# A change to a kernel

A Trainium2 kernel in raw Bass. Each change is traced through the code before it is run; then its result is given, and at the end why.

## The inputs

From the reference program:

~~~python
D_MODEL = 1024
BATCH = 1
SEQ = 256
DEPTH = 2
D_MIX = D_MODEL
W_GROUP = D_MIX // 4
HEAD_DIM = 64
ROT_DIM = HEAD_DIM // 4
ROPE_THETA = 500000.0
Q_BLOCK = 128
EPS = 1e-6
DSA_HEADS = W_GROUP // HEAD_DIM
IDX_HEADS = 8
IDX_DIM = 32
IDX_ROT = IDX_DIM // 4
DSA_TOPK = 256
NSA_HEADS = W_GROUP // HEAD_DIM
CMP_LEN = 32
CMP_STRIDE = 16
SLC_BLOCK = 64
SLC_TOPN = 16
WINDOW = 512
CONV_WIDTH = 3
POOL_GROUPS = 4
POOL_WINDOWS = (2, 4, 8, 16)
POOL_CH = W_GROUP // POOL_GROUPS
D_IN = sum(w for _, w in IN_SPLITS)
take_rows = jax.vmap(lambda a, i: a[i])
GRID_W = 64
CTX_LEN = 256
D_FF = 2816
GLA_HEADS = 4
GLA_DK = 64
GLA_DV = 128
GLA_QK = GLA_HEADS * GLA_DK
GLA_V = GLA_HEADS * GLA_DV
GLA_RANK = 16
GLA_TAU = 16.0
GLA_CHUNK = 64
MLA_HEADS = 4
MLA_D_NOPE = 128
MLA_D_ROPE = 64
MLA_D_V = 128
MLA_D_CQ = 384
MLA_D_CKV = 128
MLA_SCALE = (MLA_D_NOPE + MLA_D_ROPE) ** -0.5
NA_HEADS = 16
NA_HEAD_DIM = 64
NA_KH = 8
NA_KW = 16
ROPE_BASE = 10000.0
N_EVEN = (DEPTH + 1) // 2
def setup_inputs(seed=0):
    out = dict(first_inputs(seed))
    for name, value in second_inputs(seed + 1).items():
        if name != "x":
            out[name + "_2"] = value
    return out
def setup_inputs(seed=0):
    import zlib
    import numpy as np
    out = dict(_drawn_inputs(seed))
    spreads = {}
    factors = {'pe_cmp': 8.0,
     'gla_wg2_b_2': 2.948,
     'gla_norm_g_2': 8.0,
     'mla_q_norm_g_2': 8.0,
     'mla_kv_norm_g_2': 8.0,
     'na_rpb_2': 5.028}
    for name, (base, spread) in spreads.items():
        noise = np.random.default_rng([zlib.crc32(name.encode()), seed]).standard_normal(out[name].shape)
        drawn = base * np.exp(spread * noise) if base else spread * noise
        out[name] = __import__('jax').numpy.asarray(drawn.astype(out[name].dtype))
    for name, factor in factors.items():
        out[name] = (out[name] * factor).astype(out[name].dtype)
    return out
~~~

## The kernel

This version passes the check below. Parts that the changes do not touch are left out, as marked.

~~~python
from contextlib import ExitStack
import numpy as np
import concourse.bass as bass
from concourse import mybir
F32 = mybir.dt.float32
F32R = mybir.dt.float32r
ALU = mybir.AluOpType
ACT = mybir.ActivationFunctionType
AX = mybir.AxisListType.X
P = 128
D = 1024
KT = D // P
T = 256
DEPTH = 2
EPS = 1e-6
HD = 64
DFF = 2816
FH = DFF // P // 2
ALPHA = (2 * DEPTH) ** 0.25
TOPK = T // 4
NCMP = (T - 32) // 16 + 1
GC = 64
# ... lines 23 to 31 left out
GROUP = 12
# ... lines 33 to 39 left out
    after = {}
    for u in range(-1, 8):
        after[u] = []
# ... lines 43 to 64 left out
START, SIZE, KIND = {}, [], []
# ... lines 66 to 79 left out
FIRSTS = [START[n] for n in ("ffi100", "even", "ffi200", "ffi110", "odd", "ffi210")]
CHUNK_RING = 4
def chunk_steps():
    steps, n = {}, 0
    for m, names, per in ((0, ("ffi100", "ffo100", "ffi101"), 2), (2, ("ffi200", "ffo200", "ffi201"), 2), (3, ("ffi110", "ffo110", "ffi111"), 1)):
# ... lines 85 to 91 stand in the diff
CHUNK_STEPS, CHUNKS = chunk_steps()
CHUNKS_OF = {base: ns for steps in CHUNK_STEPS.values() for base, ns in steps}
CHUNKS_END = {m: steps[-1][1][-1] + 1 for m, steps in CHUNK_STEPS.items()}
# ... lines 95 to 100 left out
def columns(parts):
    at, o = {}, 0
    for name, n in parts:
        at[name] = (o, n)
        o += n
    return at, o
CONST, CONST_N = columns([("ident", P), ("ones", P), ("permA", P), ("permI", P), ("permM", P), ("pairsum", GROUP)])
# ... lines 108 to 112 left out
class Idx:
    def __init__(self, base, reg=None):
        self.base, self.reg = base, reg
    def __add__(self, n):
        return Idx(self.base + n, self.reg)
    @property
    def slot(self):
        return BANKED[self.base] % RING
    @property
    def turn(self):
        return BANKED[self.base] // RING
    @property
    def lent(self):
        return self.base - BANKED[self.base]
    @property
    def d(self):
        return BANKED[self.base]
    @property
    def par(self):
        return self.d % 2
    def count(self, per_group, at_zero):
        return at_zero if self.reg is None else self.reg * per_group + at_zero
def build(nc, a):
# ... lines 136 to 141 left out
    with ctx:
        base = [(nc.sbuf_base + 63) // 64 * 64]
# ... lines 144 to 154 left out
        X = fixed("X", [P, KT, 2 * T])
        xh = fixed("xh", [P, KT, 2 * T], F32R)
        xl = fixed("xl", [P, KT, 2 * T], F32R)
# ... lines 158 to 163 left out
        tiny = fixed("tiny", [P, 144])
# ... lines 165 to 177 left out
        def cst(name, tab=None, at=None):
            at, tab = at or CONST, tab or const
# ... lines 180 to 184 left out
        ident, ones = cst("ident"), cst("ones")
        PS = ctx.enter_context(nc.psum_tensor("PS", [P, 8, 512], F32))
# ... lines 187 to 190 left out
        drained = [sig("drained_even"), sig("drained_odd")]
# ... lines 192 to 238 left out
        def split_hi(act, i, n):
            act.wait_ge(slab_full[i.slot], i.count(16, 16 * (i.turn + 1)))
            if i.base >= FIRST_LEN:
                act.wait_ge(slab_used, i.count(4, i.base - 1))
            act.activation(high(i)[:, 0:n], raw[:, i.slot, 0:n], ACT.Copy).then_inc(hi_done, 1)
        def split_lo(eng, i, n, who="dve"):
            eng.wait_ge(hi_done, i.count(4, HI[i.base] + 1))
            eng.tensor_tensor(low(i)[:, 0:n], raw[:, i.slot, 0:n], high(i)[:, 0:n].bitcast(F32),
                              ALU.subtract).then_inc(lo_done[who], 1)
        def next_split(i):
            if i.base < FIRST_LEN - 1:
# ... lines 250 to 260 stand in the diff
            who = splitter(i.base)
            pe.wait_ge(lo_done[who], i.count(4, LO[who][i.base] + 1))
        def slab_begin(pe, i):
# ... lines 264 to 296 stand in the diff
                if s == 0:
                    pe.wait_ge(on["xm_lo"], ready + k + 1)
                for c in range(2):
                    o = (c * KT + k) * P
                    for g, (w, x) in enumerate(((high(j), xh), (high(j), xl), (low(j), xh))):
# ... lines 302 to 305 left out
        def token_major(pe, i, ntok, n, xhi, xlo, kts, krow=0):
# ... lines 307 to 314 left out
        def dense_one(pe, i, chunks=2, ready=None):
# ... lines 316 to 320 left out
        def bank(i):
# ... lines 322 to 327 left out
            def after(self, ins):
                self.n += 1
                ins.then_inc(self.sem, 1)
                self.eng.wait_ge(self.sem, self.n)
# ... lines 332 to 334 left out
        def inverse_root(ch, dve, out, ins):
            roots["dve"] += 1
            ins.then_inc(on["var_ready"], 1)
            dve.wait_ge(on["root_done"], roots["dve"])
            ch.after(dve.reciprocal(out, out))
        def act_root(act, out):
            roots["act"] += 1
            act.wait_ge(on["var_ready"], roots["act"])
            act.activation(out, out, ACT.Sqrt).then_inc(on["root_done"], 1)
        def bc(ap, n):
            return ap.unsqueeze(1).broadcast_to([ap.shape[0], n, ap.shape[1]])
        def bl(ap, n):
            return ap.unsqueeze(len(ap.shape)).broadcast_to(list(ap.shape) + [n])
# ... lines 348 to 354 left out
        ccol = lambda name: cst(name, c1, C1)
        def keys_of(u):
            kind, blk = UNITS[u]
# ... lines 358 to 364 stand in the diff
                    fnorm ftr fcopy fpv fhi flo qkv_ready""".split()
        on = {n: sig(n) for n in names}
        block = ctx.enter_context(nc.Block())
        STAGE_OF = {base: m for m, steps in CHUNK_STEPS.items() for base, _ in steps}
        ADA = ff["SQ"][:, :, :].rearrange("p (s a) n -> p s (a n)", s=CHUNK_RING)
        CBR = ff["CBR"]
        @block.sync
        def _(sp):
            def load_chunks(base):
                for n in CHUNKS_OF.get(base, ()):
                    m = STAGE_OF[base]
                    if n in (0, CHUNKS_END[0], CHUNKS_END[2]):
                        sp.wait_ge(on["xm_lo"], KT * (m + 1))
# ... lines 378 to 381 left out
            for name, n, f in RUNS:
                def load(i, k, name=name):
# ... lines 384 to 393 left out
                    src = a[name][bass.ds(k, 1)].rearrange("a p n -> p (a n)") if i.reg is not None else a[name][k]
                    f = SIZE[i.base]
                    sp.dma_start(raw[:, i.slot, 0:f], src[:, 0:f]).then_inc(slab_full[i.slot], 16)
# ... lines 397 to 405 left out
            sp.wait_ge(on["x_chunk"], KT * 7)
            sp.dma_start(a["out"], X[:, :, 0:T]).then_inc(out_stored, 16)
            sp.wait_ge(out_stored, 16)
        FFN_STAGES = {0: (0, 1, 0, 2 * T), 2: (0, 2, 6, 2 * T), 3: (1, 1, 0, 2 * T), 5: (1, 2, 6, T)}
        WIDTH = [2 * T, 2 * T, 2 * T, 2 * T, T, T]
        SQ, HF, SI, NRM, HH, HL = (ff[n] for n in ("SQ", "HF", "SI", "NRM", "HH", "HL"))
# ... lines 412 to 421 left out
        def last_slabs(m):
            if m in (1, 4):
                s0 = START["eout" if m == 1 else "oout"]
                return [(Idx(s0 + n), slice(2 * n, 2 * n + 2)) for n in range(4)]
            s0 = START["ffo{1}{0}1".format(*FFN_STAGES[m])]
            return [(Idx(s0 + k), slice(k, k + 1)) for k in range(KT)]
        EARLY = {m: 6 if m in (1, 4) else 7 for m in range(6)}
        SQUARES = np.cumsum([0] + [5 if m in (1, 4) else KT for m in range(6)]).tolist()
        def hidden_before(m, half):
            return ([0, 2, 3, 5].index(m) * 2 + half) * FH
        STAGES = [(0, 0), (0, 3), (0, 6), (1, 0), (1, 3), (1, 6)]
        def modulations(m):
            l, j = STAGES[m]
            for br in range(WIDTH[m - 1] // T if m else 1):
# ... lines 436 to 454 stand in the diff
            for k in range(KT):
                norm(k).then_inc(on["x_chunk"], 1)
                if m < 6:
                    if k:
                        take_rest(k - 1)
                    if k == 2:
# ... lines 461 to 468 stand in the diff
            if m < 6:
                take_rest(KT - 1)
        def last_pair(eng, i):
            for par in range(2):
                last = i.d - (i.d - par) % 2
                eng.wait_ge(drained[par], last // 2 + 1)
        def add_residual(dve, m, l, j, i, k, bank, inc):
            for br in range(WIDTH[m] // T):
                if i.reg is None:
                    xk, g = X[:, k, br * T:(br + 1) * T], mod[:, l, j, k, br:br + 1]
# ... lines 479 to 483 left out
            if inc:
                mm.then_inc(drained[i.par], 1)
            return mm
        def act_squares(act, m, i, chunks):
# ... lines 488 to 491 left out
            for part in late:
                if part.stop < chunks.stop:
                    act.wait_ge(on["x6_ready"], 1 if m == 1 else 2)
                else:
                    act.wait_ge(drained[i.par], i.d // 2 + 1)
                act.activation(SQ[:, part, 0:n], X[:, part, 0:n], ACT.Square).then_inc(on["ln_sq"], 1)
        def pool_stats(pool, ch, m, slabs):
            n = WIDTH[m]
            for s, (i, chunks) in enumerate(slabs[:-1]):
                for j, (src, sem, count) in enumerate(((X, drained[i.par], i.d // 2 + 1), (SQ, on["ln_sq"], SQUARES[m] + s + 1))):
                    pool.wait_ge(sem, count)
                    for k in range(chunks.start, chunks.stop):
                        if k == 0:
                            continue
                        ins = pool.tensor_tensor(NRM[:, j, 0:n], src[:, 0, 0:n] if k == 1 else NRM[:, j, 0:n], src[:, k, 0:n], ALU.add)
                        if k < EARLY[m] - 1:
# ... lines 508 to 563 stand in the diff
            dve_modulate(dve, m + 1, norm, centre)
        def conditions(act, n):
            act.wait_ge(cond_in, 16 * (n + 1))
            act.activation(CBR[:, :, :], CBR[:, :, :], ACT.Silu).then_inc(cond_ready, 1)
# ... lines 568 to 587 stand in the diff
                pe.wait_ge(on["ctx_lo"], 3)
            dense_pair(pe, Idx(FIRSTS[m]), n, KT * m)
            for k in range(2, FH):
                dense(pe, Idx(FIRSTS[m] + k), 2, KT, xh, xl, 0, n)
            for half in range(2):
# ... lines 593 to 600 stand in the diff
            return mod[:, :, :, :, :].rearrange("p l j k b -> p (l j k) b")[:, 24 * g:24 * g + 24, :]
        def mod_scales(dve, g):
            cols = mod_columns(g)
            mm = dve.tensor_scalar(cols[:, KT:2 * KT, :], cols[:, KT:2 * KT, :], 1.0, None, ALU.add)
            if g % 3 != 1:
                mm = dve.tensor_scalar(cols[:, 2 * KT:, :], cols[:, 2 * KT:, :], 0.5, None, ALU.mult)
            mm.then_inc(on["mod_final"], 1)
        def chunk_sums(dve, i):
            for n in CHUNKS_OF.get(i.base, ()):
# ... lines 610 to 614 left out
                at = mod_columns(1 + n // 24)[:, n % 24, :]
                for br in range(2):
                    mm = dve.tensor_tensor_reduce(out=NRM[:, 2 * br:2 * br + 2, :].rearrange("p a n -> p (a n)"), in0=ADA[:, n % CHUNK_RING, :],
                                                  in1=CBR[:, br, :], scale=1.0, scalar=0.0, op0=ALU.mult, op1=ALU.add, accum_out=at[:, br:br + 1])
# ... lines 619 to 629 stand in the diff
                        .then_inc(drained[i.par], 1)
                    dve.wait_ge(drained[i.par], i.count(2, i.d // 2 + 1))
                    if i.reg is None:
                        hh, hl = HH[:, k, 0:n], HL[:, k, 0:n]
                    else:
                        hh = HH[:, bass.ds(k, 1), 0:n].rearrange("p a t -> p (a t)")
                        hl = HL[:, bass.ds(k, 1), 0:n].rearrange("p a t -> p (a t)")
# ... lines 637 to 646 stand in the diff
                if half and m in CHUNKS_END:
                    dve.wait_ge(chunk_used, CHUNKS_END[m])
                    for g in {0: (1, 2), 2: (3, 4), 3: (5,)}[m]:
                        cols = mod_columns(g)
                        o = VEC["adab"][0] + 24 * g
                        ch.after(dve.tensor_tensor(cols, cols, bl(vec[:, o:o + 24], 2), ALU.add))
                        mod_scales(dve, g)
                steps_of(f"ffo{f}{l}{half}", down)
# ... lines 655 to 660 left out
        def pe_attend(pe, units, na, f0, g0, q_ap, k_ap, v_ap, pr, ptm):
# ... lines 662 to 680 left out
            def output(u):
# ... lines 682 to 687 left out
                rows = slice((h % 2) * HD, (h % 2) * HD + HD) if na else slice(0, P)
# ... lines 689 to 700 left out
        def act_attend(act, units, na, f0, g0, scale, pr, ptm, chunk0):
            ends = groups(units, na)
            def exp(u):
# ... lines 704 to 707 left out
                act.activation(pr[:, u % 2, 0:k1 - k0], PS[:, u % 2, 0:k1 - k0], ACT.Exp, scale=scale,
                               bias=tiny[:, u % 2:u % 2 + 1], accum_out=tiny[:, 2 + u % 2:3 + u % 2]).then_inc(on["fexp"], 1)
# ... lines 710 to 716 left out
            for u in range(len(units)):
# ... lines 718 to 723 left out
                act.activation(ptm[:, u % 2, 0:k1 - k0], PS[:, 2 + u % 2, 0:k1 - k0], ACT.Copy).then_inc(on["fcopy"], 1)
# ... lines 725 to 727 left out
        def dve_attend(dve, ch, units, na, f0, g0, scale, pr, chunk0):
            ends = groups(units, na)
            def maxima(u):
# ... lines 731 to 734 left out
                if na:
                    for half in range(2):
                        r, rows = 2 * blk + half, slice(half * HD, half * HD + HD)
# ... lines 738 to 746 left out
            def lo(g):
# ... lines 748 to 751 left out
                dve.tensor_tensor(xl[:, c, ctx_ * T:ctx_ * T + T], PS[:, 4 + g % 2, 0:T],
                                  xh[:, c, ctx_ * T:ctx_ * T + T].bitcast(F32), ALU.subtract).then_inc(on["flo"], 1)
# ... lines 754 to 767 left out
        def act_even(act, ch):
            act.wait_ge(on["x_chunk"], KT + 1)
# ... lines 770 to 772 left out
            def act_gate_logs(d):
# ... lines 774 to 776 left out
                act.activation(work(t1), work(t1), ACT.Ln, bias=1.0).then_inc(on["z_ln"], 1)
            def act_gate_exps(d):
# ... lines 779 to 781 left out
                act.activation(work(KE), work(t1), ACT.Exp, scale=-1.0)
# ... lines 783 to 785 left out
                act.activation(tiny[:, 32:48], tiny[:, 0:16], ACT.Exp).then_inc(on["ge_done"], 1)
            def turned_keys(d):
                act.wait_ge(on["kd_t"], d + 1)
                act.activation(ev["KDT"][:, :, :, :], PS[:, 4:6, :].rearrange("p a (t c) -> p a t c", c=P), ACT.Copy)\
                    .then_inc(on["kdt_done"], 1)
# ... lines 791 to 796 stand in the diff
                    act_gate_exps(0)
                if k == 7:
                    turned_keys(0)
                    act.wait_ge(drained[1 - i.par], (i.d - 1) // 2 + 1)
                    act.activation(ml["VM"][:, :, :], ev["CQ"][:, :, :], ACT.Square).then_inc(on["cq_sq"], 1)
                if k >= 7:
                    act.wait_ge(slab_used, i.base + 1)
                    act.activation(ev["RS"][:, 2 * (k - 7):2 * (k - 7) + 2, :], banks(i, 2 * T), ACT.Silu)\
                        .then_inc(drained[i.par], 1)
# ... lines 806 to 808 left out
            act.activation(CH, ev["CQ"][:, :, :], ACT.Copy).then_inc(on["cq_hi"], 1)
# ... lines 810 to 814 left out
            for k in range(7):
                act_ahead(act, Idx(START["uq"] + k))
                if k == 1:
                    act_root(act, W[:, 0:4, :])
                if k == 4:
                    act.wait_ge(on["mg_ready"], 1)
                    act.activation(xh[:, 0:4, :], ev["OA"][:, :, :], ACT.Copy).then_inc(on["mg_hi"], 1)
            act_attend(act, MLA_UNITS, False, 0, 0, MLA_SCALE, ml["PR"], ml["PTM"], 4)
            act.dma_start(CBR[:, :, :], a["cond"].rearrange("p (b n) -> p b n", b=2)).then_inc(cond_in, 16)
# ... lines 824 to 832 stand in the diff
            def gate_inputs(d):
                o, _ = SML["wg2"]
                for ft in range(2):
                    r = slice(32 * d, 32 * d + 16)
# ... lines 837 to 844 left out
            for k in range(9):
# ... lines 846 to 852 left out
                if k == 3:
                    pe.wait_ge(drained[1 - i.par], (i.d - 1) // 2 + 1)
# ... lines 855 to 857 left out
                if k == 7:
# ... lines 859 to 861 left out
                    pe.matmul(PS[:, 7, :], ones, ml["VM"][:, 3, :], start=True, stop=True).then_inc(on["cq_sum"], 1)
            last_pair(pe, Idx(s0 + 8))
            for d in range(2):
# ... lines 865 to 878 left out
                for c in ORDER[d][:7]:
                    cp, tt = c % 2, c // 2
                    rows = slice(cp * HD, cp * HD + HD)
# ... lines 882 to 890 left out
                for c in range(8):
                    cp, tt, n = c % 2, c // 2, ORDER[d].index(c)
                    tp = tt // 2
                    for h in range(4):
                        rows = slice(cp * HD, cp * HD + HD)
# ... lines 896 to 932 left out
        def dve_even(dve, ch):
            s0 = START["even"]
            S, OA, CQ = ev["S"], ev["OA"], ev["CQ"]
            chunks = lambda t: t.rearrange("p f (c t) -> p (f c) t", t=GC)
# ... lines 937 to 1010 left out
            for d in range(2):
# ... lines 1012 to 1037 left out
                for tp in range(2):
                    for cp in range(2):
                        o = OA[:, :, tp * T:(tp + 1) * T].rearrange("p h (t c i) -> p t h c i", t=2, c=2)[:, :, :, cp, :]
                        src = PS[:, 2 * tp + cp, :].rearrange("p (t h i) -> p t h i", t=2, h=4)
# ... lines 1042 to 1046 left out
                    for hp in range(2):
                        o = OA[:, :, tp * T:(tp + 1) * T].rearrange("p (f q) t -> p f q t", q=2)[:, :, hp, :]
                        src = PS[:, 4 + 2 * tp + hp, :].rearrange("p (f t) -> p f t", f=2)
# ... lines 1050 to 1055 left out
            for k in range(7):
# ... lines 1057 to 1068 left out
                mm.then_inc(drained[i.par], 1)
                if k == 0:
                    dve.wait_ge(on["gq_sum"], 1)
                    dve.tensor_scalar(rs, PS[:, 4:8, :], 1.0 / P, EPS, ALU.mult, ALU.add).then_inc(on["var_ready"], 1)
                    roots["dve"] += 1
                if k == 1:
                    dve.wait_ge(on["root_done"], roots["dve"])
# ... lines 1076 to 1092 left out
            dve.tensor_tensor(QR[:, :, 0:T], QR[:, :, 0:T], rq, ALU.add)
            dve.tensor_tensor(LK[:, 1, 0:T], LK[:, 1, 0:T], rk, ALU.add).then_inc(on["qk2_ready"], 1)
            dve_attend(dve, ch, MLA_UNITS, False, 0, 0, MLA_SCALE, ml["PR"], 4)
            dve_out(dve, ch, 1, 0, "eout")
        def act_out(act, m):
# ... lines 1098 to 1104 stand in the diff
                i = Idx(START[name] + k)
                dve_ahead(dve, i)
                for c in range(2):
                    if k == 3 and c == 0:
                        dve.wait_ge(on["half_out"], 1 if m == 1 else 2)
                    else:
                        dve.wait_ge(slab_used, i.base + 1)
# ... lines 1112 to 1117 stand in the diff
            act.dma_start(od["nmask"][:, :], a["nmask"]).then_inc(on["c3_in"], 16)
            act.dma_start(od["RPB"][:, :, :, :], a["rpb"]).then_inc(on["c3_in"], 16)
# ... lines 1120 to 1125 stand in the diff
            for k in range(12):
                i = Idx(START["odd"] + k)
                if k == 0:
                    dense_pair(pe, i, 2 * T, 4 * KT)
                elif 2 <= k < 8:
                    dense(pe, i, 2, KT, xh, xl, 0, 2 * T if k < 4 else T)
                elif k >= 8:
                    token_major(pe, i, 4, 256, xh, xl, KT)
            last_pair(pe, Idx(START["odd"] + 11))
# ... lines 1135 to 1141 left out
        def dve_odd(dve, ch):
            for k in range(12):
# ... lines 1144 to 1153 left out
                mm.then_inc(drained[i.par], 1)
            dve.wait_ge(on["c3_in"], 32)
            rp = od["RPB"][:, :, :, :].rearrange("p h d c -> p (h d) c")
            dve.tensor_tensor(rp, rp, bc(od["nmask"][:, :], 112), ALU.add).then_inc(on["qkv_ready"], 1)
# ... lines 1158 to 1170 left out
        def _(pool):
# ... lines 1172 to 1181 left out
            for l in range(DEPTH):
# ... lines 1183 to 1185 left out
                def copied(k):
                    d = BANKED[s0 + PLAN.index(("in", k))]
                    pool.wait_ge(drained[d % 2], d // 2 + 1)
# ... lines 1189 to 1214 left out
                pool.tensor_tensor(W2[:, :, 16:], pm[:, :, :], DU[:, :, 16:], ALU.subtract).then_inc(on["pool_in"], 1)
# ... lines 1216 to 1221 left out
        def _(act):
# ... lines 1223 to 1228 left out
            def softmax_exp(l, u):
                n = keys_of(u)
                act.wait_ge(on["soft_max"], l * UN + u + 1)
                for g in range(4):
                    m = act.activation(b1["SM"][:, u % 2, g, 0:n], b1["SM"][:, u % 2, g, 0:n], ACT.Exp,
                                       bias=tiny[:, 8 * (u % 2) + g:8 * (u % 2) + g + 1],
                                       accum_out=tiny[:, 16 + 8 * (u % 2) + g:17 + 8 * (u % 2) + g])
                m.then_inc(on["exp_done"], 1)
            def block1(l):
# ... lines 1238 to 1250 left out
                def ada_step(pos, a_):
                    if l == DEPTH - 1 and a_ == ADA_N - 1:
                        act.wait_ge(slab_used, s0 + pos + 1)
                        act.activation(TR[:, :], PS[:, 7, :], ACT.Copy).then_inc(on["tr_ready"], 1)
                for pos, (kind, k) in enumerate(PLAN[:UNITS_AT]):
# ... lines 1256 to 1270 left out
                    if k == 7:
                        act.wait_ge(on["gates_e"], 2 * l + 1)
                        act.activation(tiny[:, 64:88], tiny[:, 64:88], ACT.Exp, scale=-1.0).then_inc(on["gates_e"], 1)
# ... lines 1274 to 1283 left out
                    if k >= 12:
                        act.wait_ge(slab_used, i.base + 1)
                        act.activation(b1["SG"][:, 2 * (k - 12):2 * (k - 12) + 2, :], bank(i), ACT.Silu)\
                            .then_inc(drained[i.par], 1)
# ... lines 1288 to 1290 left out
                for u in range(UN):
                    if u + 1 < UN:
                        softmax_exp(l, u + 1)
                    act.wait_ge(on["pt_ready"], l * UN + u + 1)
                    if u >= 2:
                        act.wait_ge(on["pv_done"], l * UN + u - 1)
# ... lines 1297 to 1301 left out
                    m.then_inc(on["pt_copied"], 1)
                    if u == 1:
                        act.wait_ge(on["mix_rest"], l + 1)
                        act.activation(xh[:, 4:8, 0:T], b1["MIX"][:, 4:8, :], ACT.Copy).then_inc(on["mixh_done"], 1)
                    for step in UNIT_ADA[u]:
                        ada_step(*step)
                    if l == DEPTH - 1 and u == ADA_N // 2 - 1:
                        act.wait_ge(slab_used, LENT[-1] + 1)
                        act.dma_start(X[:, :, T:2 * T], a["ctx"]).then_inc(on["ctx_in"], 16)
                act.wait_ge(on["o_taken"], 4 * l + 4)
                act.activation(xh[:, 0:4, 0:T], b1["MIX"][:, 0:4, :], ACT.Copy).then_inc(on["mixh_done"], 1)
                for k in range(4):
                    i = Idx(s0 + PLAN.index(("out", k)))
                    act_ahead(act, i)
                    if l == DEPTH - 1 and k < 3:
# ... lines 1317 to 1319 left out
                        for c in CTX_PARTS[k]:
                            m = act.activation(xh[:, c, T:2 * T], X[:, c, T:2 * T], ACT.Identity, bias=mod[:, 0, 0, c, 1:2],
                                               scale=mod[:, 0, 1, c, 1:2])
                        m.then_inc(on["ctx_hi"], 1)
                    act.wait_ge(drained[i.par], i.d // 2 + 1)
                    squares(k)
# ... lines 1326 to 1331 stand in the diff
            o, _ = CONST["pairsum"]
            for c in range(4):
                m = pe.matmul(PS[:, 7, GROUP * c:GROUP * (c + 1)], TR[:, c * P:(c + 1) * P], const[:, o:o + GROUP],
                              start=True, stop=True)
            m.then_inc(on["mod_cols"], 1)
        def ada_slab(pe, l, pos, j):
            i = Idx(START[f"layer{l}"] + pos)
# ... lines 1339 to 1350 left out
        def _(pe):
# ... lines 1352 to 1360 left out
            def scores(l, u):
                kind, blk = UNITS[u]
                if u >= 2:
                    pe.wait_ge(on["soft_max"], l * UN + u - 1)
# ... lines 1365 to 1486 left out
        def _(dve):
# ... lines 1488 to 1492 left out
            def soft1(l, u):
# ... lines 1494 to 1496 left out
                if kind == "A":
                    bias = b1["AB"][:, 0:P] if blk == 0 else b1["AB"][:, P:]
                elif kind == "C":
                    bias = ccol("cmpm")[:, 16 * blk:16 * blk + NCMP]
                else:
                    bias = ccol("tri")[:, P:2 * P] if blk == 0 else ccol("tri")
# ... lines 1503 to 1505 left out
                src = PS[:, 2 + (u % 2) * 2:4 + (u % 2) * 2, :].rearrange("p a (b t) -> p (a b) t", b=2)[:, :, 0:n]
# ... lines 1507 to 1509 left out
                dve.tensor_scalar(nm, nm, FLOOR, None, ALU.min).then_inc(on["soft_max"], 1)
# ... lines 1511 to 1521 left out
                dve.tensor_tensor(s, s, bl(r, n), ALU.mult).then_inc(on["p_ready"], 1)
            def take_o(l, u):
                kind, blk = UNITS[u]
                dve.wait_ge(on["pv_done"], l * UN + u + 1)
                c0 = 0 if kind == "A" else 2
# ... lines 1527 to 1557 left out
            def rope(l, j):
# ... lines 1559 to 1561 left out
                src = PS[:, 2:4, :] if j == 0 else PS[:, 2:6, :]
                src = src.rearrange("p a b -> p (a b)")[:, 0:nch * T].rearrange("p (c t) -> p c t", t=T)
# ... lines 1564 to 1578 left out
            def block1(l):
# ... lines 1580 to 1605 left out
                def mod_group():
# ... lines 1607 to 1610 left out
                    src = PS[:, 7, 0:4 * GROUP].rearrange("p (q c s b) -> p q s c b", q=2, c=2, b=2)
# ... lines 1612 to 1731 left out
                for par in range(2):
                    last = i.d - (i.d - par) % 2
# ... lines 1734 to 1745 left out
def spans(splits):
    at, o = {}, 0
    for name, n in splits:
        at[name] = np.arange(o, o + n)
# ... lines 1750 to 1758 left out
def rope_tables(pos_angles, head, rot, interleaved=False):
# ... lines 1760 to 1762 left out
    for p in range(P):
# ... lines 1764 to 1766 left out
        if interleaved:
            f, first, partner = d // 2, d % 2 == 0, p ^ 1
        else:
            half = rot // 2
            f, first, partner = d % half, d < half, p + half if d < half else p - half
# ... lines 1772 to 1802 left out
def pack(x, norm_w, w_in, w_out, conv_w, pe_cmp, w_cmp_k, w_cmp_v, pool_w, pool_scale, final_norm_w,
# ... lines 1804 to 1814 left out
    for l in range(DEPTH):
# ... lines 1816 to 1820 left out
        dense = [pair("a_qi"), slab(w, np.tile(s["a_ki"], 4), dup("a_k")), pair("a_q"), pair("b_q"), slab(w, dup("b_ks"), dup("b_kw")),
# ... lines 1822 to 1830 left out
    cols = np.arange(DFF)
# ... lines 1832 to 1855 left out
    shift = np.arange(64)[None, :] - (np.arange(P) % 64)[:, None] + 15
# ... lines 1857 to 1885 left out
~~~

## The check

Each version is built for the chip and then run in the instruction-level simulator with its race detector on. The run must end, and the outputs must be finite and agree with the reference within bounds. A version can fail by a data race, a semaphore race, a deadlock, NaN or inf, wrong values, a read of memory that it has not written, or a refusal by the build. The simulator fills memory that was never written with NaN and refuses most reads of bytes that still belong to an earlier tile. The race detector takes semaphore waits and drains, with what follows from them, as order. Queue order serves between TensorE's matmuls and transposes, except in the row-tile case below; on another engine it does not order a compute instruction's write after an earlier compute instruction's read, whatever the distance. It also counts as data races, when nothing orders them, two engines on one PSUM bank and 32-partition quadrant, reads included; two matmuls from different row tiles of one tiling mode into one bank and quadrant; and two Pool instructions in which different Q7 cores both read or both write the same 16 partitions, the cores being counted from each operand's start partition. A wait on an engine's compute instruction covers its earlier compute instructions. Most reads of SBUF or PSUM bytes last written under another tensor's name are refused, padding included.

## Change 1, to the kernel above

~~~diff
--- before.py
+++ after.py
@@ -85,7 +85,10 @@
         steps[m] = []
         for name in names:
             for k in range(FH if name.startswith("ffi") else KT):
-                c = per if name.startswith("ffi") else (k % 2) * per // 2 if per == 2 else int(k < 2)
+                if name.startswith("ffi"):
+                    c = per if name.endswith("1") or k >= 2 else 0
+                else:
+                    c = 1 if per == 2 else k % 2
                 steps[m].append((START[name] + k, list(range(n, n + c))))
                 n += c
     return steps, n
@@ -250,11 +253,11 @@
                 return SPLIT[i.d + 2] - i.base if i.d + 2 < BANKED[FIRST_LEN] else 0
             return 1 if width(i, 1) else 0
         def act_ahead(act, i):
-            n = 0 if i.base in FIRSTS else next_split(i)
+            n = 0 if i.base - 1 in FIRSTS else 2 if i.base in FIRSTS else next_split(i)
             if n:
                 split_hi(act, i + n, width(i, n))
         def dve_ahead(dve, i):
-            n = 0 if i.base in FIRSTS else next_split(i)
+            n = 0 if i.base - 1 in FIRSTS else 2 if i.base in FIRSTS else next_split(i)
             if n and splitter(i.base + n) == "dve":
                 split_lo(dve, i + n, width(i, n))
         def wait_split(pe, i):
@@ -264,33 +267,28 @@
             wait_split(pe, i)
             if i.d >= 2:
                 pe.wait_ge(drained[i.par], i.count(2, i.d // 2))
-        def product(pe, out, i, tiles, rows=slice(0, P), ready=None, between=None):
+        def product(pe, out, i, tiles, rows=slice(0, P), ready=None):
             hi, rest_ = high(i), low(i)
             for n, (o, h, lo) in enumerate(tiles):
-                if between is not None and n in between:
-                    between[n]()
                 if ready is not None:
                     pe.wait_ge(ready[0], ready[1] + n + 1)
                 for j, (w, x) in enumerate(((hi, h), (hi, lo), (rest_, h))):
                     m = pe.matmul(out, w[rows, o:o + P], x, start=n == 0 and j == 0,
                                   stop=n == len(tiles) - 1 and j == 2)
             return m
-        def dense(pe, i, chunks, kts, xhi, xlo, c0, c1_, ready=None, first_done=None, between=None):
+        def dense(pe, i, chunks, kts, xhi, xlo, c0, c1_, ready=None, first_done=None):
             slab_begin(pe, i)
             for c in range(chunks):
                 m = product(pe, PS[:, 2 * i.par + c, 0:c1_ - c0], i,
                             [((c * kts + k) * P, xhi[:, k, c0:c1_], xlo[:, k, c0:c1_]) for k in range(kts)],
-                            ready=None if c else ready, between=between if c == chunks - 1 else None)
+                            ready=None if c else ready)
                 if c == 0 and first_done is not None:
                     m.then_inc(first_done, 1)
             m.then_inc(slab_used, 1)
         def dense_pair(pe, i, n, ready):
             slab_begin(pe, i)
-            order = [(0, k) for k in range(3)]
-            for k in range(3, KT):
-                order += [(0, k), (1, k - 3)]
-            order += [(1, k) for k in range(KT - 3, KT)]
-            for s, k in order:
+            order = [(0, 0), (0, 1), (0, 2), (1, 0), (0, 3), (1, 1), (0, 4), (1, 2), (0, 5), (0, 6), (1, 3), (0, 7)]
+            for s, k in order + [(1, k) for k in range(4, KT)]:
                 j = i + s
                 if (s, k) == (1, 0):
                     slab_begin(pe, j)
@@ -358,7 +356,7 @@
             return NCMP if kind == "C" else P * (blk + 1)
         names = """xl_written mix_rest x_chunk v_done cz_zero tr_ready mod_cols late_in ctx_in kc_raw conv_done
                     sq_ready rms_in rms_out xm_written perms_done roped blk_ready idx_scores_out idx_relu idx_used scores_out
-                    soft_max exp_done p_ready pt_ready pt_copied pv_done o_taken pool_in pool_out var_ready root_done mixh_done x6_ready half_out x_centred rstd_ready rstd_out ctx_hi ctx_lo
+                    soft_max exp_done p_ready pt_ready pt_copied pv_done o_taken pool_in pool_out var_ready root_done mixh_done x6_ready half_out x_centred row_ready row_out ln_all ln_sixth v_act ctx_hi ctx_lo
                     mixl_done gates_e kc_ready rms_sum sc_ready mod_final xm_hi xm_lo x_scaled gate_act h_hi h_lo ln_sq ln_in
                     ln_sum z_out z_in z_ln ge_in ge_done kq_ready kd_t kdt_done att_out att_masked u_out s_ready og_out oa_done
                     gq_sum gq_sq mg_hi mg_ready cq_sq cq_sum cq_ready cq_hi cq_lo qk2_ready rm_out c2_in c3_in fmax fsoft fexp
@@ -436,19 +434,27 @@
                 cols = slice(br * T, (br + 1) * T)
                 yield cols, (lambda k: mod[:, l, j + 1, k, br:br + 1]), (lambda k: mod[:, l, j, k, br:br + 1])
         def act_modulate(act, m):
-            split_hi(act, Idx(FIRSTS[m] + 1), SIZE[FIRSTS[m] + 1])
             for k in range(KT):
                 act.wait_ge(on["x_chunk"], KT * m + k + 1)
-                for cols, scale, shift in modulations(m):
-                    mm = act.activation(xh[:, k, cols], X[:, k, cols], ACT.Identity, bias=shift(k), scale=scale(k))
+                if k:
+                    for cols, scale, shift in modulations(m):
+                        mm = act.activation(SQ[:, k, cols], X[:, k, cols], ACT.Identity, bias=shift(k), scale=scale(k))
+                    mm.then_inc(on["v_act"], 1)
+                    act.wait_ge(on["v_act"], (KT - 1) * m + k)
+                    cols = slice(0, WIDTH[m - 1] if m else T)
+                    mm = act.activation(xh[:, k, cols], SQ[:, k, cols], ACT.Copy)
+                else:
+                    for cols, scale, shift in modulations(m):
+                        mm = act.activation(xh[:, k, cols], X[:, k, cols], ACT.Identity, bias=shift(k), scale=scale(k))
                 mm.then_inc(on["xm_hi"], 1)
-            act.wait_ge(on["xm_hi"], KT * (m + 1))
-            act.wait_ge(on["v_done"], KT * (m + 1))
+        def act_scale(act, m):
+            act.wait_ge(on["xm_lo"], KT * (m + 1))
             act.activation(X[:, :, 0:WIDTH[m]], X[:, :, 0:WIDTH[m]], ACT.Copy, scale=ALPHA).then_inc(on["x_scaled"], 1)
         def dve_modulate(dve, m, norm, centre=None):
             n = WIDTH[m - 1] if m else T
             def take_rest(k):
-                dve.wait_ge(on["v_done"], KT * m + k + 1)
+                if k == 0:
+                    dve.wait_ge(on["v_done"], m + 1)
                 dve.wait_ge(on["xm_hi"], KT * m + k + 1)
                 dve.tensor_tensor(xl[:, k, 0:n], SQ[:, k, 0:n], xh[:, k, 0:n].bitcast(F32), ALU.subtract)\
                     .then_inc(on["xm_lo"], 1)
@@ -461,8 +467,8 @@
                         split_lo(dve, Idx(FIRSTS[m] + 1), SIZE[FIRSTS[m] + 1])
                 if centre is not None and k + 2 < KT:
                     centre(k + 2)
-                if m < 6:
-                    dve.wait_ge(on["x_chunk"], KT * m + k + 1)
+                if m < 6 and k == 0:
+                    dve.wait_ge(on["x_chunk"], KT * m + 1)
                     for cols, scale, shift in modulations(m):
                         mm = dve.tensor_scalar(SQ[:, k, cols], X[:, k, cols], scale(k), shift(k), ALU.mult, ALU.add)
                     mm.then_inc(on["v_done"], 1)
@@ -508,56 +514,57 @@
                             ch.after(ins)
                         else:
                             ins.then_inc(on["ln_in"], 1)
-        def pe_columns(pe, m, j, src, first=False):
-            for t in range(WIDTH[m] // P):
-                mm = pe.matmul(PS[:, 5, 4 * j + t:4 * j + t + 1], src[:, t * P:(t + 1) * P], ones[:, 0:1],
-                               start=first and t == 0, stop=True, skip_group_check=True)
-            return mm
-        def pe_early(pe, m):
+        def pe_sums(pe, m):
             n = WIDTH[m]
             for j in range(2):
-                pe.wait_ge(on["ln_in"], 2 * m + j + 1)
-                pe_columns(pe, m, j, NRM[:, j, 0:n], j == 0)
-            pe.matmul(PS[:, 4, 0:n], ones, NRM[:, 0, 0:n], start=True, stop=False)
-        def pe_sixth(pe, m):
-            n = WIDTH[m]
-            pe.wait_ge(on["x6_ready"], 1 if m == 1 else 2)
-            pe_columns(pe, m, 0, X[:, 6, 0:n])
-            pe.matmul(PS[:, 4, 0:n], ones, X[:, 6, 0:n], start=False, stop=False)
-            pe.wait_ge(on["ln_sq"], SQUARES[m] + 4)
-            pe_columns(pe, m, 1, SQ[:, 6, 0:n])
-        def pe_sums(pe, m):
+                pe.wait_ge(on["ln_all"], 2 * m + j + 1)
+                for t in range(n // P):
+                    mm = pe.matmul(PS[:, 5 + 2 * j, t:t + 1], NRM[:, j, t * P:(t + 1) * P], ones[:, 0:1], start=True, stop=True)
+                mm.then_inc(on["ln_sum"], 1)
+            for bank, at in ((4, 120), (6, 128)):
+                pe.wait_ge(on["row_ready"], 2 * m + (1 if bank == 4 else 2))
+                for t in range(n // P):
+                    mm = pe.matmul(PS[:, bank, t * P:(t + 1) * P], tiny[:, at + t:at + t + 1].broadcast_to([P, P]), ident,
+                                   start=True, stop=True)
+                mm.then_inc(on["row_out"], 1)
+        def sum_late(dve, m, k):
             n, (i, _) = WIDTH[m], last_slabs(m)[-1]
-            pe.wait_ge(drained[i.par], i.d // 2 + 1)
-            pe_columns(pe, m, 0, X[:, 7, 0:n])
-            pe.wait_ge(on["ln_sq"], SQUARES[m + 1])
-            pe_columns(pe, m, 1, SQ[:, 7, 0:n]).then_inc(on["ln_sum"], 1)
-            pe.matmul(PS[:, 4, 0:n], ones, X[:, 7, 0:n], start=False, stop=True).then_inc(on["ln_sum"], 1)
-            pe.wait_ge(on["rstd_ready"], m + 1)
-            for t in range(n // P):
-                mm = pe.matmul(PS[:, 6, t * P:(t + 1) * P], tiny[:, 128 + t:129 + t].broadcast_to([P, P]), ident,
-                               start=True, stop=True)
-            mm.then_inc(on["rstd_out"], 1)
+            if k == 7:
+                dve.wait_ge(drained[i.par], i.d // 2 + 1)
+            else:
+                dve.wait_ge(on["x6_ready"], 1 if m == 1 else 2)
+            for j in range(2):
+                if j:
+                    dve.wait_ge(on["ln_sq"], SQUARES[m + 1] - 7 + k)
+                if k == 7 and m in (1, 4):
+                    dve.wait_ge(on["ln_sixth"], 2 * (1 if m == 1 else 2) - 1 + j)
+                mm = dve.tensor_tensor(NRM[:, j, 0:n], NRM[:, j, 0:n], (X, SQ)[j][:, k, 0:n], ALU.add)
+                mm.then_inc(on["ln_all" if k == 7 else "ln_sixth"], 1)
         def post_norm(dve, ch, m):
             n, nt = WIDTH[m], WIDTH[m] // P
-            mean, mu, mu2, var = NRM[:, 2, 0:n], tiny[:, 120:120 + nt], tiny[:, 124:124 + nt], tiny[:, 128:128 + nt]
+            mu, mu2, var = (tiny[:, o:o + nt] for o in (120, 124, 128))
             def centre(k):
-                dve.tensor_tensor(X[:, k, 0:n], X[:, k, 0:n], mean, ALU.subtract).then_inc(on["x_centred"], 1)
+                dve.tensor_tensor(X[:, k, 0:n], X[:, k, 0:n], PS[:, 4, 0:n], ALU.subtract).then_inc(on["x_centred"], 1)
+            dve.wait_ge(on["ln_in"], 2 * m + 2)
+            i, chunks = last_slabs(m)[-1]
+            for k in range(chunks.stop - 1, chunks.stop):
+                sum_late(dve, m, k)
             dve.wait_ge(on["ln_sum"], 2 * m + 1)
-            ch.after(dve.tensor_scalar(mu, PS[:, 5, 0:nt], 1.0 / D, None, ALU.mult))
+            dve.tensor_scalar(mu, PS[:, 5, 0:nt], 1.0 / D, None, ALU.mult).then_inc(on["row_ready"], 1)
+            dve.wait_ge(on["row_ready"], 2 * m + 1)
             ch.after(dve.tensor_tensor(mu2, mu, mu, ALU.mult))
-            ch.after(dve.scalar_tensor_tensor(out=var, in0=PS[:, 5, 4:4 + nt], scalar=1.0 / D, in1=mu2, op0=ALU.mult, op1=ALU.subtract))
+            dve.wait_ge(on["ln_sum"], 2 * m + 2)
+            ch.after(dve.scalar_tensor_tensor(out=var, in0=PS[:, 7, 0:nt], scalar=1.0 / D, in1=mu2, op0=ALU.mult, op1=ALU.subtract))
             dve.tensor_scalar(var, var, 0.0, EPS, ALU.max, ALU.add).then_inc(on["var_ready"], 1)
             roots["dve"] += 1
-            dve.wait_ge(on["ln_sum"], 2 * m + 2)
-            ch.after(dve.tensor_scalar(mean, PS[:, 4, 0:n], 1.0 / D, None, ALU.mult))
             dve.wait_ge(on["root_done"], roots["dve"])
-            dve.reciprocal(var, var).then_inc(on["rstd_ready"], 1)
+            dve.reciprocal(var, var).then_inc(on["row_ready"], 1)
+            dve.wait_ge(on["row_out"], 2 * m + 1)
             for k in range(2):
                 centre(k)
             if m < 5:
                 dve.wait_ge(on["mod_final"], m + 2)
-            dve.wait_ge(on["rstd_out"], m + 1)
+            dve.wait_ge(on["row_out"], 2 * m + 2)
             def norm(k):
                 dve.wait_ge(on["x_centred"], KT * m + k + 1)
                 return dve.tensor_tensor(X[:, k, 0:n], X[:, k, 0:n], PS[:, 6, 0:n], ALU.mult)
@@ -568,20 +575,29 @@
         def act_ffn(act, m):
             l, f, j, n = FFN_STAGES[m]
             act_modulate(act, m)
-            if m == 2:
-                conditions(act, 1)
             for half in range(2):
                 def gate(i, k):
-                    act_ahead(act, i)
+                    if i.base not in FIRSTS:
+                        act_ahead(act, i)
                     act.wait_ge(slab_used, i.count(4, i.base + 1))
                     act.activation(SI[:, i.par, 0:n], PS[:, 2 * i.par, 0:n], ACT.Silu).then_inc(on["gate_act"], 1)
+                    if i.base in FIRSTS:
+                        act_ahead(act, i)
+                    if i.base - 2 in FIRSTS:
+                        if m == 2:
+                            conditions(act, 1)
+                        act_scale(act, m)
                 (runs_of if half else lambda e, name, step: steps_of(name, step))(act, f"ffi{f}{l}{half}", gate)
                 if half == 0:
                     runs_of(act, f"ffo{f}{l}0", lambda i, k: act_ahead(act, i))
             for i, chunks in last_slabs(m):
                 act_ahead(act, i)
                 act_squares(act, m, i, chunks)
-            act_root(act, tiny[:, 128:128 + n // P])
+            act_end(act, m)
+        def act_end(act, m):
+            act_root(act, tiny[:, 128:128 + WIDTH[m] // P])
+            if m < 5:
+                split_hi(act, Idx(FIRSTS[m + 1] + 1), SIZE[FIRSTS[m + 1] + 1])
         def pe_ffn(pe, m):
             l, f, j, n = FFN_STAGES[m]
             if m == 0:
@@ -593,8 +609,7 @@
                 if half:
                     runs_of(pe, f"ffi{f}{l}1", lambda i, k: dense(pe, i, 2, KT, xh, xl, 0, n))
                 def down(i, k):
-                    dense(pe, i, 1, FH, HH, HL, 0, n, (on["h_lo"], hidden_before(m, half)) if k == 0 else None,
-                          between={9: lambda: pe_early(pe, m)} if half and k == KT - 1 else None)
+                    dense(pe, i, 1, FH, HH, HL, 0, n, (on["h_lo"], hidden_before(m, half)) if k == 0 else None)
                 steps_of(f"ffo{f}{l}{half}", down)
             pe_sums(pe, m)
         def mod_columns(g):
@@ -619,11 +634,11 @@
                 mm.then_inc(chunk_used, 1)
         def dve_ffn(dve, ch, m):
             l, f, j, n = FFN_STAGES[m]
-            dve.wait_ge(on["x_scaled"], m + 1)
             for half in range(2):
                 h0 = hidden_before(m, half)
                 def hidden(i, k):
-                    dve_ahead(dve, i)
+                    if i.base not in FIRSTS:
+                        dve_ahead(dve, i)
                     dve.wait_ge(on["gate_act"], k + (h0 + 1))
                     hf = HF[:, i.par, 0:n]
                     dve.tensor_tensor(hf, SI[:, i.par, 0:n], PS[:, 2 * i.par + 1, 0:n], ALU.mult)\
@@ -637,10 +652,14 @@
                     dve.tensor_copy(hh, hf).then_inc(on["h_hi"], 1)
                     dve.wait_ge(on["h_hi"], k + (h0 + 1))
                     dve.tensor_tensor(hl, hf, hh.bitcast(F32), ALU.subtract).then_inc(on["h_lo"], 1)
+                    if i.base in FIRSTS:
+                        dve_ahead(dve, i)
                     chunk_sums(dve, i)
                 steps_of(f"ffi{f}{l}{half}", hidden)
                 def down(i, k):
                     dve_ahead(dve, i)
+                    if half == 0 and k == 0:
+                        dve.wait_ge(on["x_scaled"], m + 1)
                     dve.wait_ge(slab_used, i.count(4, i.base + 1))
                     add_residual(dve, m, l, j + 2, i, k, 2 * i.par, True)
                     chunk_sums(dve, i)
@@ -791,6 +810,8 @@
             for k in range(9):
                 i = Idx(s0 + k)
                 act_ahead(act, i)
+                if k == 2:
+                    act_scale(act, 1)
                 if k == 4:
                     act_gate_logs(0)
                 if k == 5:
@@ -824,9 +845,7 @@
             act_out(act, 1)
         def pe_out(pe, m):
             for i, chunks in last_slabs(m):
-                last = chunks.stop == KT
-                dense(pe, i, 2, KT, xh, xl, 0, WIDTH[m], first_done=on["half_out"] if last else None,
-                      between={2: lambda: pe_early(pe, m), 6: lambda: pe_sixth(pe, m)} if last else None)
+                dense(pe, i, 2, KT, xh, xl, 0, WIDTH[m], first_done=on["half_out"] if chunks.stop == KT else None)
             pe_sums(pe, m)
         def pe_even(pe):
             s0 = START["even"]
@@ -1098,7 +1117,7 @@
             for i, chunks in last_slabs(m):
                 act_ahead(act, i)
                 act_squares(act, m, i, chunks)
-            act_root(act, tiny[:, 128:128 + WIDTH[m] // P])
+            act_end(act, m)
         def dve_out(dve, ch, m, l, name):
             dve.wait_ge(on["x_scaled"], m + 1)
             for k in range(4):
@@ -1112,6 +1131,8 @@
                     mm = add_residual(dve, m, l, 5, i, 2 * k + c, 2 * i.par + c, c == 1)
                     if k == 3 and c == 0:
                         mm.then_inc(on["x6_ready"], 1)
+                        dve.wait_ge(on["ln_in"], 2 * m + 2)
+                        sum_late(dve, m, 6)
             post_norm(dve, ch, m)
         def act_odd(act, ch):
             act.wait_ge(on["x_chunk"], 4 * KT + 1)
@@ -1120,6 +1141,8 @@
             act_modulate(act, 4)
             for k in range(12):
                 act_ahead(act, Idx(START["odd"] + k))
+                if k == 2:
+                    act_scale(act, 4)
             act_attend(act, NA_UNITS, True, 16, 8, 1.0, od["NP"], od["NPT"], 0)
             act_out(act, 4)
         def pe_odd(pe):
@@ -1326,6 +1349,7 @@
             for l in range(DEPTH):
                 block1(l)
             act_root(act, tiny3[:, :])
+            split_hi(act, Idx(FIRSTS[0] + 1), SIZE[FIRSTS[0] + 1])
             scalar_block2(act, ch)
         def turn_group(pe):
             pe.wait_ge(on["tr_ready"], 1)
~~~

### Trace

1. Hunks in order.
 - `chunk_steps`: new number of chunks per step.
 - `act_ahead`/`dve_ahead`: offset 2 at a stage's first slab, 0 at its second.
 - `product`/`dense`: `between` goes. `dense_pair`: new literal order, banks 0 to 3.
 - Names: `rstd_ready`, `rstd_out` go; `row_ready`, `row_out`, `ln_all`, `ln_sixth`, `v_act` come.
 - `act_modulate`: chunks 1 to 7 go X to SQ to xh on ACT. `act_scale` is separate. DVE makes only chunk 0, so `v_done` counts one per stage.
 - `pe_sums`, `sum_late`, `post_norm`: NRM rows 0 and 1, banks 4 to 7, `tiny[120:132]`.
 - `act_ffn`, `dve_ffn`, `act_even`, `act_odd`, `dve_out`, `act_end` and the end of block 1: splits, scaling and waits move.

2. Chunk totals. Stage 0: `ffi100` gives 9·2=18, `ffo100` 8, `ffi101` 11·2=22, in all 48. Stage 2 is also 48. Stage 3: 9+4+11=24. These fill mod groups (1,2), (3,4) and (5,). Does `steps[-1][1][-1]` meet an empty list? The last step is k=10 of a name ending in 1, so it is non-empty. `CHUNKS_END` stays 48, 96, 120, and the first chunks 0, 48, 96 still match the SP test.

3. ADA is a view of SQ. Can a chunk DMA overwrite a v still in use? SP waits `xm_lo >= KT*(m+1)` before a stage's first chunk; DVE's last v read carries that increment, and each read waited on `xm_hi`, which follows ACT's copy. Closed. The first chunk now belongs to base+2 rather than base, so the SP block falls later in the slab sequence. The ring waits in SP are left out, but the density never exceeds two per slab, as before, and a chunk waits for one four earlier, consumed at least two steps before.

4. Splits. `high` buffers are protected by `slab_used >= i.base-1`. For base+2 this means slab base is finished. The order of `hi_done` is base (split by the preceding slab), base+1 (early), base+2 (at step base), nothing at base+1, then base+3 at base+2: the same order as before. The early split is issued once after block 1 and in `act_end` for m=0..4, six for the six removed from `act_modulate`. Both `act_ffn` and `act_out` reach `act_end`.

5. Can the early split deadlock? It waits `slab_used >= FIRSTS[m+1]`, meaning the stage's last slab, which PE issues with no need of `act_end`. Formerly the same split preceded every `xm_hi`, so slab base+1 could not depend on modulation results. At `even` k=0 ACT waits for slab base; that needs `xm_lo` up to 8, and ACT has already issued all `xm_hi`. DVE's wait for base+2 before draining base is met, since PE slab base needs only earlier drains. In the FFN both ahead calls follow the first slab's work. Closed.

6. `dense_pair`: slab 0 appears for k=0..7 and slab 1 for k=0..3, then 4..7 are appended. Only s=0 waits `xm_lo`. (1,0) follows (0,2), (1,1) follows (0,3), (1,3) follows (0,6), (1,4) follows (0,7). Every x chunk of s=1 is already covered, and slab 0 finishes before slab 1. Slab 1's low half comes from DVE at k=2, which waits on nothing from PE.

7. `act_modulate`. For m=0, k=1, `v_act` becomes 1 and the wait is 7·0+1. For m=3, k=4 it is 25 and 21+4. For m=5, k=7 it is 42 and 35+7. The read-after-write inside ACT is thus waited. `take_rest(k)` waits `xm_hi`, whose instruction follows the SQ write; for k=0 it also waits `v_done >= m+1`. The width is T at m=0 and WIDTH[m-1] afterwards, and equals the columns written on both engines.

8. Who still uses SQ[:, k] when ACT writes it? ACT waits `x_chunk`, incremented by DVE after `post_norm`. DVE had waited `ln_in 2m+2` (Pool's reads) and `ln_sq SQUARES[m+1]` (ACT's square writes), and waited on `ln_sum`, which follows its own `ln_all` adds. For m=0, DVE formerly wrote SQ[:, k] right after norm(k), so ACT's write after the same norm(k) inherits what DVE had observed. The block 1 aliases are left out; nothing printed contradicts this.

9. `act_scale` writes X after `xm_lo >= 8(m+1)`. DVE's X reads and norms precede that increment, and ACT's X reads are ordered through `xm_hi` then `xm_lo`; the context reads at m=0 are earlier on the same engines. Readers of scaled X: `dve_ffn` waits `x_scaled` at half 0, down k=0, and `dve_out` waits it at its start. Could the down wait be skipped because k is a register? `steps_of(name, step)` is given no engine and PE's `k == 0` relies on integers, so it is unrolled. ACT scales at gate k=2, whose needs (`slab_used`, splits) do not include DVE's down step. DVE's first HF write waits `gate_act`, so the dropped early wait leaves no gap.

10. `conditions(act, 1)` now comes at gate k=2. The first chunk needing it is DVE's step k=2. ACT at that point waits only for PE and slab loads up to base+3. SP blocks on the ring only at chunk four of the stage, used by base+4. No printed cycle; the `cond_ready` wait itself is left out.

11. Sums. Pool adds chunks 0..5 (EARLY 6) in out stages and 0..6 in FFN stages, giving two `ln_in` each. `sum_late(6)` for m=1 waits `x6_ready` 1 and `ln_sq` SQUARES[2]-1, the fourth of five squares; `ln_sixth` becomes 1, 2. For m=4 it becomes 3, 4. `sum_late(7)` waits 2·1-1+j = 1, 2, or 3, 4. Is there a cycle with ACT's sixth square? ACT needs `x6_ready`, incremented before DVE's wait, and its `act_ahead` needs slab i+1 loaded and slab i-1 used. Closed. In `post_norm` the range is (chunks.stop-1, stop), k=7 only, so nothing is counted twice.

12. PE sums: `ln_all 2m+1` then `2m+2`. Columns t=0..3 in bank 5, then bank 7, each a single start/stop matmul. The Trainium skill's PSUM page says `first_mm` clears bits and not data, so earlier columns survive. DVE reads bank 5 after `ln_sum 2m+1` while PE writes bank 7: different banks. Bank 7 is newly used here: earlier ACT or DVE readers precede `ln_all`, because DVE waited on ACT's last square.

13. Rows. `mu` increments `row_ready` to 2m+1, PE writes bank 4 and `row_out` becomes 2m+1. The reciprocal gives 2m+2, and PE writes bank 6 with `row_out` 2m+2. DVE reads bank 4 only after 2m+1 and bank 6 after 2m+2. A broadcast column times ident gives tiny[n] on every partition: the mean. The tiny ranges 120-123, 124-127 and 128-131 are disjoint, so PE's read of mu does not meet ACT's root. Next-stage writes to tiny follow `row_out`. `mu2` is ordered by the `row_ready` wait, and `var` by `ch.after`. Each DVE instruction has one PSUM input.

14. `centre` overwrites X after Pool (`ln_in`), ACT (`ln_sq`) and DVE's sums (through `ln_all` to `ln_sum`) have read it. NRM is rewritten later by chunk sums or Pool, after DVE saw both `ln_sum` counts. Next uses of banks 4 and 6 by PE follow `xm_lo`, which is after the last centre and norm reads. Closed.

15. Net three semaphores are added; the total cannot be formed from the printed lines, against 256 in hardware. No tensor grows.

16. No fault is found. The riskiest new access is ACT's write of SQ[:, k], over memory shared with chunk loads and squares; `act.wait_ge(on["x_chunk"], KT * m + k + 1)` closes it behind DVE's `ln_in` and `ln_sq` waits. What remains open is left-out code: block 1 aliases, SP's chunk order and the semaphore total. The forecast is that the version passes.

Verdict before the run: it passes the check (chance of passing: 85 in 100).

### Result

The version passed the check. It also gave the right result on a Trainium2 chip.

## Why change 1 passed

A near version failed with a data race:

~~~text
PsumBankConflict: PSUM bank conflict (core 0): DVE READ(PS) and the earlier PE WRITE(PS) both use PSUM bank 5, partitions 0-31, and nothing orders them: the earlier instruction is PE instruction #3836 and engine DVE is only synchronized with PE instructions through #3832.
Prior Instruction I-7144 :  PE Matmult out=[dt.float32@PS_set+2567:[[4096, 128], [1, 1]]] in=[dt.float32@const_58_set+128:[[652, 128], [1, 1]], dt.float32@NRM_90_set+896:[[2048, 128], [1, 128]]] start_tensor_calc=True stop_tensor_calc=True tile_size=(128, 128) tile_position=(0, 0)  update:S[ln_sum]++1
[cut]
~~~

From that version to this one:

~~~diff
--- before.py
+++ after.py
@@ -520,5 +520,5 @@
                 pe.wait_ge(on["ln_all"], 2 * m + j + 1)
                 for t in range(n // P):
-                    mm = pe.matmul(PS[:, 5, 4 * j + t:4 * j + t + 1], NRM[:, j, t * P:(t + 1) * P], ones[:, 0:1], start=True, stop=True)
+                    mm = pe.matmul(PS[:, 5 + 2 * j, t:t + 1], NRM[:, j, t * P:(t + 1) * P], ones[:, 0:1], start=True, stop=True)
                 mm.then_inc(on["ln_sum"], 1)
             for bank, at in ((4, 120), (6, 128)):
@@ -555,5 +555,5 @@
             ch.after(dve.tensor_tensor(mu2, mu, mu, ALU.mult))
             dve.wait_ge(on["ln_sum"], 2 * m + 2)
-            ch.after(dve.scalar_tensor_tensor(out=var, in0=PS[:, 5, 4:4 + nt], scalar=1.0 / D, in1=mu2, op0=ALU.mult, op1=ALU.subtract))
+            ch.after(dve.scalar_tensor_tensor(out=var, in0=PS[:, 7, 0:nt], scalar=1.0 / D, in1=mu2, op0=ALU.mult, op1=ALU.subtract))
             dve.tensor_scalar(var, var, 0.0, EPS, ALU.max, ALU.add).then_inc(on["var_ready"], 1)
             roots["dve"] += 1
~~~

The tightest place is the early read of the sums. `post_norm` waits only for `on["ln_sum"], 2 * m + 1` and then reads `PS[:, 5, 0:nt]`, while PE may already run the j=1 matmuls. Here those write `PS[:, 5 + 2 * j, t:t + 1]`, which is bank 7. `var` reads bank 7 only after `2 * m + 2`, so the first read needs no order against them.

The near version put both sums in bank 5 at column `4 * j + t`. The message fits exactly. Offset 2567 is 5·512 + 7, hence j=1, t=3, and the NRM offset 896 is 512 + 3·128. DVE was synchronized through #3832 and the write is #3836, four instructions later, the length of the j=1 group. The DVE read is not printed in full; likely it is the `mu` instruction. Different columns do not help: the check states the rule as one bank and 32-partition quadrant, and the Trainium skill's PSUM page says that two engines there at once raise a hardware error and that disjoint columns still collide.

The other new order is carried by waits: ACT's SQ writes by `x_chunk`, its reread by `v_act`, and the scaling of X by `xm_lo`.

The trace in hindsight. The forecast was right. Step 12 decided the near version's case with "different banks"; step 16 ranked the SQ write as riskier.

Step 12 is false in "Columns t=0..3": for m=4 and 5 WIDTH is 256, so t is 0..1. Step 6 is false in "waits on nothing from PE": `split_lo` waits for `hi_done`, and ACT's split behind it waits for `slab_used` at `FIRSTS[m]`, which PE raises. Step 5 had shown that this wait closes. Step 5's "`xm_lo` up to 8" holds only as a count within the stage: the semaphore runs on over the stages, so at `even` (m=1) slab base needs 16. Step 10 is false in "waits only for PE and slab loads": `conditions(act, 1)` itself also waits for `cond_in`, raised by a DMA that ACT issued earlier, in `act_even`.

Steps 3, 8, 9, 10 and 15 rested partly on left-out lines (the chunk ring, block 1 aliases, context reads, `cond_ready`, the semaphore total). The pass in the simulator and the right result on the chip settle those doubts for this version.

To carry over. When a consumer's wait is split so that it reads one PSUM result while TensorE still writes the next, check that the two results lie in different banks or quadrants; separate columns are not enough.
